# A change to a kernel

A Trainium2 kernel in Tile for eight cores. Each change is traced through the code before it is run; then its result is given, and at the end why.

## The reference

~~~python
import jax, jax.numpy as jnp
from jax import lax
import numpy as np
D_MODEL = 2048
BATCH = 1
SEQ = 1024
DEPTH = 1
GRID_W = 64
NA_HEADS = 8
NA_HEAD_DIM = 128
NA_WIDTH = NA_HEADS * NA_HEAD_DIM
NA_MAX_ROWS = 8
NA_COLS = 16
SG_GROUPS = 8
SG_GROUP_DIM = 128
SG_WIDTH = SG_GROUPS * SG_GROUP_DIM
SG_CHUNK = 128
SPLIT_WIDTHS = (NA_WIDTH, NA_WIDTH, NA_WIDTH, NA_WIDTH, SG_WIDTH, SG_WIDTH, SG_WIDTH, D_MODEL, D_MODEL)
N_IN = sum(SPLIT_WIDTHS)
SPLIT_POINTS = tuple(int(s) for s in np.cumsum(SPLIT_WIDTHS)[:-1])
RMS_EPS = 1e-6
LN_EPS = 1e-5
kernel_name = "hybrid_natten_gmlp_encoder"
def rms_norm(x, g):
    xf = x.astype(jnp.float32)
    y = xf * lax.rsqrt(jnp.mean(xf * xf, axis=-1, keepdims=True) + RMS_EPS)
    return (y * g.astype(jnp.float32)).astype(x.dtype)
def layer_norm(x, g, b):
    xf = x.astype(jnp.float32)
    mu = jnp.mean(xf, axis=-1, keepdims=True)
    xc = xf - mu
    var = jnp.mean(xc * xc, axis=-1, keepdims=True)
    y = xc * lax.rsqrt(var + LN_EPS) * g.astype(jnp.float32) + b.astype(jnp.float32)
    return y.astype(x.dtype)
def neighbourhood_attention(q, k, v, rpb, rows):
    kr = min(NA_MAX_ROWS, rows)
    col = jnp.arange(GRID_W)
    col_start = jnp.clip(col - NA_COLS // 2, 0, GRID_W - NA_COLS)
    col_idx = col_start[:, None] + jnp.arange(NA_COLS)[None, :]
    dc = col_idx - col[:, None] + (NA_COLS - 1)
    rpb_c = rpb[:, :, dc]
    scale = NA_HEAD_DIM ** -0.5
    b = q.shape[0]
    def one_row(r):
        rs = jnp.clip(r - kr // 2, 0, rows - kr)
        k_rows = lax.dynamic_slice_in_dim(k, rs, kr, axis=1)
        v_rows = lax.dynamic_slice_in_dim(v, rs, kr, axis=1)
        k_win = k_rows[:, :, col_idx]
        v_win = v_rows[:, :, col_idx]
        q_r = lax.dynamic_index_in_dim(q, r, axis=1, keepdims=False)
        dr = rs + jnp.arange(kr) - r + (NA_MAX_ROWS - 1)
        bias = rpb_c[:, dr].transpose(0, 2, 1, 3)
        s = jnp.einsum('bqhd,bkqchd->bhqkc', q_r, k_win).astype(jnp.float32) * scale
        s = s + bias[None].astype(jnp.float32)
        p = jax.nn.softmax(s.reshape(b, NA_HEADS, GRID_W, kr * NA_COLS), axis=-1)
        p = p.reshape(s.shape).astype(v.dtype)
        return jnp.einsum('bhqkc,bkqchd->bqhd', p, v_win)
    out = lax.map(one_row, jnp.arange(rows))
    return out.transpose(1, 0, 2, 3, 4)
def spatial_gating(u, v, ln_g, ln_b, w_s, b_s):
    b, t, _ = v.shape
    v = layer_norm(v, ln_g, ln_b)
    vc = v.reshape(b, t // SG_CHUNK, SG_CHUNK, SG_GROUPS, SG_GROUP_DIM)
    s = jnp.einsum('gst,bntgc->bnsgc', w_s, vc) + b_s.T[None, None, :, :, None]
    return u * s.reshape(b, t, SG_WIDTH)
def hybrid_layer(x, pre_g, post_g, w_in, rpb, ln_g, ln_b, w_s, b_s, w_pa, w_pb, w_out):
    b, t, _ = x.shape
    rows = t // GRID_W
    h = rms_norm(x, pre_g)
    proj = jnp.einsum('btd,dn->btn', h, w_in)
    q, k, v, z_a, u, vs, z_b, g_a, g_b = jnp.split(proj, SPLIT_POINTS, axis=-1)
    grid = (b, rows, GRID_W, NA_HEADS, NA_HEAD_DIM)
    y_a = neighbourhood_attention(q.reshape(grid), k.reshape(grid), v.reshape(grid), rpb, rows)
    y_a = y_a.reshape(b, t, NA_WIDTH) * jax.nn.silu(z_a)
    y_b = spatial_gating(u, vs, ln_g, ln_b, w_s, b_s) * jax.nn.silu(z_b)
    merged = (jax.nn.sigmoid(g_a) * jnp.einsum('btc,cd->btd', y_a, w_pa)
              + jax.nn.sigmoid(g_b) * jnp.einsum('btc,cd->btd', y_b, w_pb))
    out = jnp.einsum('btd,de->bte', merged, w_out)
    return x + rms_norm(out, post_g)
def setup_float32(seed: int = 0) -> dict:
    key = jax.random.key(0)
    ks = jax.random.split(key, 14)
    f32 = jnp.float32
    n = lambda k, shape: jax.random.normal(k, shape, f32)
    return {
        "x": n(ks[0], (BATCH, SEQ, D_MODEL)),
        "pre_norm_g": 1.0 + 0.02 * n(ks[1], (DEPTH, D_MODEL)),
        "post_norm_g": 1.0 + 0.02 * n(ks[2], (DEPTH, D_MODEL)),
        "w_in": n(ks[3], (DEPTH, D_MODEL, N_IN)) * D_MODEL ** -0.5,
        "na_rpb": 0.1 * n(ks[4], (DEPTH, NA_HEADS, 2 * NA_MAX_ROWS - 1, 2 * NA_COLS - 1)),
        "sg_ln_g": 1.0 + 0.02 * n(ks[5], (DEPTH, SG_WIDTH)),
        "sg_ln_b": 0.02 * n(ks[6], (DEPTH, SG_WIDTH)),
        "sg_w": n(ks[7], (DEPTH, SG_GROUPS, SG_CHUNK, SG_CHUNK)) * SG_CHUNK ** -0.5,
        "sg_b": 1.0 + 0.02 * n(ks[8], (DEPTH, SG_GROUPS, SG_CHUNK)),
        "w_proj_a": n(ks[9], (DEPTH, NA_WIDTH, D_MODEL)) * NA_WIDTH ** -0.5,
        "w_proj_b": n(ks[10], (DEPTH, SG_WIDTH, D_MODEL)) * SG_WIDTH ** -0.5,
        "w_out": n(ks[11], (DEPTH, D_MODEL, D_MODEL)) * D_MODEL ** -0.5,
    }
def reference_float32(x, pre_norm_g, post_norm_g, w_in, na_rpb, sg_ln_g, sg_ln_b, sg_w, sg_b,
              w_proj_a, w_proj_b, w_out):
    for l in range(DEPTH):
        x = hybrid_layer(x, pre_norm_g[l], post_norm_g[l], w_in[l], na_rpb[l], sg_ln_g[l],
                         sg_ln_b[l], sg_w[l], sg_b[l], w_proj_a[l], w_proj_b[l], w_out[l])
    return x
_first_inputs = setup_float32
def setup_float32(seed=0):
    import zlib
    import numpy as np
    out = dict(_first_inputs(seed))
    spreads = {}
    factors = {'post_norm_g': 31.014,
     'na_rpb': 107.651,
     'sg_ln_g': 95.514,
     'sg_ln_b': 92.795,
     'sg_b': 109.005,
     'w_proj_a': 3.451}
    for name, (base, spread) in spreads.items():
        noise = np.random.default_rng([zlib.crc32(name.encode()), seed]).standard_normal(out[name].shape)
        drawn = base * np.exp(spread * noise) if base else spread * noise
        out[name] = __import__('jax').numpy.asarray(drawn.astype(out[name].dtype))
    for name, factor in factors.items():
        out[name] = (out[name] * factor).astype(out[name].dtype)
    return out
_narrow_inputs = setup_float32
def setup_float32(seed=0):
    out = dict(_narrow_inputs(seed))
    wider = {'post_norm_g': 3.11, 'sg_ln_g': 4.63, 'sg_ln_b': 4.63, 'sg_b': 4.63}
    for name, times in wider.items():
        mean = out[name].mean()
        out[name] = (mean + times * (out[name] - mean)).astype(out[name].dtype)
    return out
_drawn_inputs = setup_float32
def setup_float32(seed=0):
    import zlib
    import numpy as np
    out = dict(_drawn_inputs(seed))
    spreads = {}
    factors = {}
    for name, (base, spread) in spreads.items():
        noise = np.random.default_rng([zlib.crc32(name.encode()), seed]).standard_normal(out[name].shape)
        drawn = base * np.exp(spread * noise) if base else spread * noise
        out[name] = __import__('jax').numpy.asarray(drawn.astype(out[name].dtype))
    for name, factor in factors.items():
        out[name] = (out[name] * factor).astype(out[name].dtype)
    return out
def setup_inputs():
    return {k: jnp.asarray(v).astype(jnp.bfloat16) for k, v in setup_float32(0).items()}
def reference(**inputs):
    out = reference_float32(**{k: v.astype(jnp.float32) for k, v in inputs.items()})
    return jax.tree.map(lambda v: v.astype(jnp.bfloat16), out)
~~~

## The kernel

This version passes the check below.

~~~python
from concourse import bass, mybir
from concourse.libnrt import PhysicalAddress
from concourse.replica_groups import get_dma_mask_from_physical, logical_to_physical_core_id
F32 = mybir.dt.float32
BF = mybir.dt.bfloat16
ALU = mybir.AluOpType
ACT = mybir.ActivationFunctionType
AX = mybir.AxisListType
GROUPS = [list(range(8))]
NEG = -1.0e30
REST = {mybir.EngineType.PE, mybir.EngineType.DVE, mybir.EngineType.Activation, mybir.EngineType.Pool}
ALL8 = ("core_a", "core_b", "hbm")
def input_shard_spec():
    return {
        "x": (None, ALL8, None),
        "post_norm_g": (None, ALL8),
        "na_rpb": (None, ALL8, None, None),
        "sg_ln_g": (None, ALL8),
        "sg_ln_b": (None, ALL8),
        "sg_w": (None, ALL8, None, None),
        "sg_b": (None, ALL8, None),
        "w_proj_a": (None, None, ALL8),
        "w_proj_b": (None, None, ALL8),
        "w_out": (None, None, ALL8),
    }
def kernel(tc, ins, outs):
    nc = tc.nc
    V, S, P, T, D = nc.vector, nc.scalar, nc.gpsimd, nc.tensor, nc.sync
    out = outs[0][0]
    x = ins["x"][0]
    w_in = ins["w_in"][0]
    from contextlib import ExitStack
    with ExitStack() as es:
        es.enter_context(tc.manual_schedule(engines={mybir.EngineType.SP}))
        cst = es.enter_context(tc.sbuf_pool(name="cst", bufs=1))
        wts = es.enter_context(tc.sbuf_pool(name="wts", bufs=1))
        act = es.enter_context(tc.sbuf_pool(name="act", bufs=1))
        shr = es.enter_context(tc.sbuf_pool(name="shr", bufs=1))
        hT = [shr.tile([128, 4096], BF, name=f"hT{p}", tag=f"hm{p}") for p in range(4)]
        rsr = shr.tile([128, 8, 129], F32, name="rsr")
        sta = shr.tile([128, 8, 8, 6], F32, name="sta")
        ya = [shr.tile([128, 8, 512], BF, name=f"ya{h}") for h in range(2)]
        yb = [shr.tile([128, 8, 512], BF, name=f"yb{h}") for h in range(2)]
        PIECES = [(0, 1), (1, 1), (2, 2), (4, 2), (6, 2), (8, 4), (12, 4)]
        def hpiece(i):
            k0, n = PIECES[i]
            return hT[k0 // 4][:, 1024 * (k0 % 4):1024 * (k0 % 4 + n)].rearrange("p (r f) -> p r f", r=8)
        def hblk(k, t0, n):
            i = max(j for j in range(7) if PIECES[j][0] <= k)
            c = 128 * (k - PIECES[i][0])
            return hpiece(i)[:, t0:t0 + n, c:c + 128]
        mg0 = [shr.tile([128, 4096], BF, name=f"mg0{b}") for b in range(2)]
        ogc = [shr.tile([128, 8, 256], BF, name=f"og{n}", tag=f"og{n}") for n in range(3)]
        st_a = shr.tile([128, 3, 8, 1], F32, name="st_a")
        xs = shr.tile([128, 8, 256], BF, name="xs")
        shared1 = [t[:] for t in hT + mg0 + ogc] + [rsr[:], sta[:], st_a[:], xs[:]] + [t[:] for t in ya + yb]
        vrows = nc.dram_tensor("v_rows", [1024, 128], BF)
        vgrps = nc.dram_tensor("v_groups", [8, 16, 8, 128], BF)
        tabd = nc.dram_tensor("rpb_table", [128, 384], BF)
        scr = nc.dram_tensor("rpb_rows", [26, 497], BF)
        with tc.collective(replica_groups=GROUPS, shared_outs=shared1, sems=23) as cc:
            sem = list(cc.sems)
            def gather(dst, src, i, pat):
                inc = cc.remote_dma_broadcast_einops(dst, src, remote_sem=sem[i], repeat=pat)
                cc.wait_inc(sem[i], inc, acquire=[dst])
            with tc.psum_pool(name="ps0", bufs=1) as ps0, tc.manual_schedule(engines=REST):
                st = act.tile([16, 128], BF, name="st", tag="ptb", bufs=2)
                xo = act.tile([128, 2048], BF, name="xo")
                for a, b in ((0, 512), (512, 1024), (1024, 2048)):
                    D.dma_start(out=xo[:, a:b], in_=x[:, a:b])
                    if a == 0:
                        D.dma_start(out=st[:], in_=ins["pre_norm_g"][0].rearrange("(a b) -> a b", b=128))
                pida = S.partition_id()
                pid = D.partition_id()
                w1 = [wts.tile([128, 4, 4, 128], BF, name=f"w1_{p}", tag=f"w1_{p}") for p in range(4)]
                def load_w1(k0, n, eng, pid, parts, eng2=None, pid2=None):
                    rows = w_in[128 * k0:128 * (k0 + n), :]
                    w = w1[k0 // 4][:, k0 % 4:k0 % 4 + n]
                    for i in parts:
                        c = 128 * pid + (5120 if i == 3 else 1024 * i)
                        eng.dma_start(out=w[:, :, i, :], in_=rows[:, bass.ds(c, 128)].rearrange("(k p) n -> p k n", p=128))
                    if n <= 2:
                        for k in range(n):
                            if eng2 is not None and k == n - 1:
                                eng, pid = eng2, pid2
                            eng.dma_start(out=w[:, k, 0:3, :],
                                          in_=rows[128 * k:128 * k + 128, bass.ds(pid * 128, 3072)].rearrange(
                                              "p (s n) -> p s n", n=1024)[:, :, 0:128])
                ident = cst.tile([128, 128], BF, name="ident")
                P.memset(ident[:], 0.0)
                P.affine_select(out=ident[:], in_=ident[:], pattern=[[-1, 128]], compare_op=ALU.not_equal,
                                fill=1.0, base=0, channel_multiplier=1)
                pidp = P.partition_id()
                zero = act.tile([128, 512], BF, name="zero", tag="pr", bufs=2)
                V.memset(zero[:], 0.0)
                ones = cst.tile([128, 128], BF, name="ones")
                V.memset(ones[:], 1.0)
                eps = cst.tile([128, 1], F32, name="eps")
                V.memset(eps[:], 1e-6)
                j1 = cst.tile([128, 1], F32, name="j1")
                S.activation(j1[:], eps[:], ACT.Sqrt)
                load_w1(0, 1, S, pida, (3,))
                mhalf = cst.tile([128, 8], F32, name="mhalf")
                V.memset(mhalf[:], -0.5)
                gT = cst.tile([128, 17], F32, name="gT")
                wT = cst.tile([128, 128], BF, name="wT")
                Tc = cst.tile([128, 128], F32, name="Tc")
                warm = ps0.tile([128, 512], F32, name="warm")
                def spin(n):
                    for _ in range(n):
                        T.matmul(warm[:], lhsT=zero[:, 0:128], rhs=zero[:], start=True, stop=True)
                spin(4)
                stp = ps0.tile([128, 16], BF, name="stp")
                T.transpose(stp[:], st[:], ident[0:16, 0:16])
                V.tensor_copy(gT[:, 0:16], stp[:])
                sq = act.tile([128, 2048], BF, name="sq", tag="ot")
                ss = act.tile([128, 4], F32, name="ss")
                ms = act.tile([128, 2], F32, name="ms")
                rmsg = act.tile([128, 129], F32, name="rmsg", tag="os")
                dg = act.tile([128, 2, 128], BF, name="dg", tag="pn", bufs=2)
                for i, (k0, n) in enumerate(PIECES):
                    tp = ps0.tile([128, 4, 128], BF, name="tp", bufs=3)
                    for b in range(n):
                        T.transpose(tp[:, b, :], xo[:, 128 * (k0 + b):128 * (k0 + b) + 128], ident[:])
                    h_ = act.tile([128, n, 128], BF, name=f"hs{i}", tag=f"hs{i - 1}" if i else "hsa")
                    V.tensor_tensor(h_[:], tp[:, 0:n, :], gT[:, k0:k0 + n].unsqueeze(2).to_broadcast([128, n, 128]),
                                    ALU.mult)
                    gather(hpiece(i), h_[:].rearrange("p a b -> p (a b)"), i if i < 6 else 22,
                           "R p f -> S p R f")
                    if i >= 2:
                        spin((1, 1, 0, 0, 1)[i - 2])
                    if i == 0:
                        P.memset(w1[0][0:1, 1:2, :, 0:1], 0.0)
                        load_w1(1, 1, D, pid, (3,), S, pida)
                        for i in range(3):
                            S.activation(sq[:, 512 * i:512 * i + 512], xo[:, 512 * i:512 * i + 512], ACT.Square,
                                         accum_out=ss[:, i:i + 1])
                    elif 1 <= i <= 3:
                        load_w1(*PIECES[i + 1], P, pidp, (3,))
                    elif i == 4:
                        load_w1(*PIECES[5], P, pidp, (3, 2, 0, 1))
                    elif i == 5:
                        load_w1(*PIECES[6], P, pidp, (3, 2, 0, 1))
                V.tensor_tensor_reduce(out=sq[:, 1536:2048], in0=xo[:, 1536:2048], in1=xo[:, 1536:2048],
                                       scale=1.0, scalar=0.0, op0=ALU.mult, op1=ALU.add, accum_out=ss[:, 3:4])
                V.tensor_reduce(ms[:, 0:1], ss[:], AX.X, ALU.add)
                S.activation(ms[:, 1:2], ms[:, 0:1], ACT.Sqrt, scale=1.0 / 2048, bias=eps[:])
                V.reciprocal(rmsg[:, 128:129], ms[:, 1:2])
                V.tensor_scalar(dg[:, 0, :], ident[:], rmsg[:, 128:129], None, ALU.mult)
                V.scalar_tensor_tensor(dg[:, 1, :], ident[:], rmsg[:, 128:129], dg[:, 0, :], ALU.mult, ALU.subtract)
                wsg = cst.tile([128, 128], BF, name="wsg")
                P.dma_start(out=wsg[:], in_=ins["sg_w"][0, 0])
                bb = cst.tile([128, 128], BF, name="bb")
                P.dma_start(out=bb[:], in_=ins["sg_ln_b"][0].partition_broadcast(128))
                bsg = cst.tile([1, 128], BF, name="bsg")
                P.dma_start(out=bsg[:], in_=ins["sg_b"][0])
                rpb = ins["na_rpb"][0, 0].flatten()
                P.dma_start(out=scr[:, 0:465], in_=rpb.partition_broadcast(26))
                P.dma_start(out=scr[:, 465:497], in_=rpb[0:32].partition_broadcast(26))
                pg = cst.tile([128, 256], BF, name="pg")
                P.dma_start(out=pg[:], in_=ins["post_norm_g"][0].partition_broadcast(128))
                lg = cst.tile([128, 1], BF, name="lg")
                P.dma_start(out=lg[:], in_=ins["sg_ln_g"][0].rearrange("(p o) -> p o", o=1))
                Gr = cst.tile([128, 16, 24], BF, name="Gr")
                D.dma_start(out=tabd[:, :].rearrange("(r c) (a b) -> r (c a) b", c=8, b=24),
                            in_=bass.AP(scr[:, :].tensor, 497 + 7 * 31 + 7, [[466, 16], [31, 128], [1, 24]]))
                wz = [wts.tile([128, 4, 3, 128], BF, name=f"wz_{p}", tag=f"wz_{p}") for p in range(4)]
                def load_wz(i):
                    for p in range(4):
                        D.dma_start(out=wz[p][:, :, i, :],
                                    in_=w_in[512 * p:512 * p + 512, bass.ds(pid * 128 + 1024 * (3, 6, 4)[i], 128)].rearrange(
                                        "(k p) n -> p k n", p=128))
                load_wz(0)
                D.dma_start(out=Gr[:].rearrange("p a b -> p (a b)"), in_=tabd[:, :])
                load_wz(1)
                G = cst.tile([128, 3, 16, 8], BF, name="G")
                Gi = cst.tile([128, 3, 16, 8], BF, name="Gi")
                mrow = cst.tile([128, 16], BF, name="mrow")
                P.memset(mrow[:], 0.0)
                P.affine_select(out=mrow[:, 0:8], in_=mrow[:, 0:8], pattern=[[8, 8]], compare_op=ALU.is_ge,
                                fill=NEG, base=39, channel_multiplier=-1)
                P.affine_select(out=mrow[:, 8:16], in_=mrow[:, 8:16], pattern=[[-8, 8]], compare_op=ALU.is_ge,
                                fill=NEG, base=-40, channel_multiplier=1)
                mct = cst.tile([128, 16, 8], F32, name="mct")
                P.memset(mct[:], NEG)
                P.affine_select(out=mct[:], in_=mct[:], pattern=[[-8, 16], [-1, 8]], compare_op=ALU.is_ge,
                                fill=0.0, base=-1, channel_multiplier=1)
                P.affine_select(out=mct[:], in_=mct[:], pattern=[[8, 16], [0, 8]], compare_op=ALU.is_ge,
                                fill=0.0, base=7, channel_multiplier=-1)
                mcol = cst.tile([128, 2, 8], F32, name="mcol")
                V.tensor_reduce(mcol[:, 0, :], mct[:].rearrange("p r c -> p c r"), AX.X, ALU.add)
                V.tensor_scalar(mcol[:, 1, :], mcol[:, 0, :], -1.0, NEG, ALU.mult, ALU.add)
                V.tensor_tensor(G[:].rearrange("p k r c -> p r k c"), Gr[:].rearrange("p r (k c) -> p r k c", k=3),
                                mrow[:].unsqueeze(2).unsqueeze(3).to_broadcast([128, 16, 3, 8]), ALU.add)
                for i in range(2):
                    V.tensor_tensor(Gi[:, 2 * i], G[:, 2 * i], mcol[:, i, :].unsqueeze(1).to_broadcast([128, 16, 8]), ALU.add)
                V.tensor_copy(Gi[:, 1], G[:, 1])
                V.tensor_copy(gT[:, 16:17], lg[:])
            qT = act.tile([128, 1024], BF, name="qT")
            kT = act.tile([128, 1024], BF, name="kT")
            rsq = act.tile([128, 8, 128], F32, name="rsq", tag="z2a")
            vn0 = act.tile([128, 8, 128], BF, name="vn0")
            vv = act.tile([128, 8, 128], BF, name="vv")
            vsf = act.tile([128, 8, 128], F32, name="vsf", tag="vsf")
            stl = act.tile([128, 8, 6], F32, name="stl")
            with tc.psum_pool(name="ps1", bufs=1, reuse_waits="tile") as ps1:
                pv = [ps1.tile([128, 2, 256], F32, name=f"pv{i}") for i in range(4)]
                pk1 = ps1.tile([128, 512], F32, name="pk1")
                pq = [ps1.tile([128, 512], F32, name=f"pq{h}") for h in range(2)]
                pk = [ps1.tile([128, 512], F32, name="pk0"), pk1]
                with tc.manual_schedule(engines={mybir.EngineType.PE}):
                    def qk_piece(k0, n, groups):
                        for s, h in groups:
                            for k in range(k0, k0 + n):
                                T.matmul((pq, pk)[s][h][:].rearrange("p (a n) -> p a n", a=4),
                                         lhsT=w1[k // 4][:, k % 4, s, :],
                                         rhs=hblk(k, 4 * h, 4), start=(k == 0), stop=(k == 15))
                    def v_piece(k0, n):
                        for t in range(8):
                            for k in range(k0, k0 + n):
                                T.matmul(pv[t // 2][:, t % 2, :], lhsT=hblk(k, t, 1)[:, 0, :],
                                         rhs=w1[k // 4][:, k % 4, 2:4, :],
                                         start=(k == 0 and t % 2 == 0), stop=(k == 15),
                                         skip_group_check=True)
                    qk_piece(0, 1, [(0, 0), (0, 1), (1, 0)])
                    v_piece(0, 1)
                    for k0, n in ((1, 1), (2, 1), (3, 1)) + tuple(PIECES[3:]):
                        v_piece(k0, n)
                        if k0 == 2:
                            for i in range(2):
                                T.matmul(pk1[:, 0:128], lhsT=ones[:], rhs=dg[:, i, :], start=(i == 0), stop=(i == 1))
                            V.tensor_copy(rmsg[:, 0:128], pk1[:, 0:128])
                            gather(rsr[:], rmsg[:], 10, "R p f -> S p R f")
                            inc = cc.remote_dma_broadcast_einops(xs[:], xo[:].rearrange("p (s e) -> p s e", s=8), remote_sem=sem[21],
                                                                 rearrange="R p S e -> S p R e")
                            cc.wait_inc(sem[21], inc, acquire=[xs[:]])
                        qk_piece(k0, n, [(0, 0), (0, 1), (1, 0)])
                        if k0 >= 2:
                            qk_piece(0 if k0 == 2 else k0, 3 if k0 == 2 else n, [(1, 1)])
                V.tensor_scalar(rsq[:], rsr[:, :, 0:128], 128 ** -0.5, None, ALU.mult)
                for i in range(4):
                    for j in range(2):
                        t = 2 * i + j
                        S.mul(vn0[:, t, :], pv[i][:, j, 0:128], rsr[:, t, 128:129])
                        V.bn_stats(stl[:, t, :], pv[i][:, j, 128:256])
                    S.copy(vsf[:, 2 * i:2 * i + 2, :], pv[i][:, :, 128:256])
                D.dma_start(out=vrows[:, :].rearrange("(a p) d -> p a d", p=128), in_=vn0[:])
                D.dma_start(out=vgrps[:, :, :, :].rearrange("g r c d -> r g (c d)"),
                            in_=vrows[:, :].rearrange("(r g c) d -> r g (c d)", g=8, c=8))
                D.dma_start(out=vv[:], in_=vgrps[:, :, :, :].rearrange("g r c d -> (r c) g d"))
                gather(sta[:].rearrange("p a b c -> p a (b c)"), stl[:].rearrange("p b c -> p (b c)"), 11, "R p f -> S p R f")
                for h in range(2):
                    a = slice(4 * h, 4 * h + 4)
                    for s in range(2):
                        qo, ko = (t[:].rearrange("p (g a s c) -> p s a g c", g=8, a=8, s=2)[:, s, a] for t in (qT, kT))
                        qi, ki = (t[h][:].rearrange("p (a s g c) -> p s a g c", a=4, s=2, g=8)[:, s] for t in (pq, pk))
                        ri = rsr[:, a, 0:128].rearrange("p a (s g c) -> p s a g c", s=2, g=8)[:, s]
                        V.tensor_tensor(qo, qi, rsq[:, a].rearrange("p a (s g c) -> p s a g c", s=2, g=8)[:, s], ALU.mult)
                        V.tensor_tensor(ko, ki, ri, ALU.mult)
            load_wz(2)
            wpa = wts.tile([128, 8, 256], BF, name="wpa")
            D.dma_start(out=wpa[:], in_=ins["w_proj_a"][0].rearrange("(k p) n -> p k n", p=128))
            wpb = wts.tile([128, 8, 256], BF, name="wpb")
            D.dma_start(out=wpb[:], in_=ins["w_proj_b"][0].rearrange("(k p) n -> p k n", p=128))
            ps2 = es.enter_context(tc.psum_pool(name="ps2", bufs=1, reuse_waits="tile"))
            def acc_tile():
                return ps2.tile([128, 512], F32, name="acc", tag="acc", bufs=4)
            def proj_in(w, i, width, h):
                ps = acc_tile()
                for k in range(16):
                    p, b = k // 4, k % 4
                    lhsT = w[p][:, b, i, :] if width == 1 else w[p][:, b, 128 * i:128 * i + 128]
                    T.matmul(ps[:].rearrange("p (a n) -> p a n", a=4), lhsT=lhsT, rhs=hblk(k, 4 * h, 4),
                             start=(k == 0), stop=(k == 15))
                return ps
            z2a = act.tile([128, 1024], F32, name="z2a", tag="z2a")
            z2b = act.tile([128, 1024], F32, name="z2b")
            uz = act.tile([128, 1024], F32, name="uz")
            def rsv(h):
                return rsr[:, 4 * h:4 * h + 4, 0:128]
            def r4(ap):
                return ap.rearrange("p (a n) -> p a n", a=4)
            def silu2(dst, ps, h):
                c = slice(512 * h, 512 * h + 512)
                V.scalar_tensor_tensor(r4(dst[:, c]), r4(ps[:]), 0.5, rsv(h), ALU.mult, ALU.mult)
                th = act.tile([128, 512], F32, name="th", tag="th", bufs=2)
                S.activation(th[:], dst[:, c], ACT.Tanh)
                V.scalar_tensor_tensor(dst[:, c], th[:], 1.0, dst[:, c], ALU.add, ALU.mult)
            def attention(g):
                k0 = max(g - 1, 0)
                nb = 3 if 0 < g < 7 else 2
                tab = G[:, 1:3] if g == 0 else G[:, 0:2] if g == 7 else Gi[:]
                n = 128 * nb
                sp = ps2.tile([128, 384], F32, name="sp")
                T.matmul(sp[:, 0:n], lhsT=qT[:, 128 * g:128 * g + 128], rhs=kT[:, 128 * k0:128 * k0 + n],
                         start=True, stop=True)
                sb = act.tile([128, 384], F32, name="sb", tag="sb", bufs=2)
                mx = act.tile([128, 4], F32, name="mx", tag="mx", bufs=2)
                V.tensor_tensor_reduce(out=sb[:, 0:n], in0=sp[:, 0:n], in1=tab.rearrange("p k r c -> p (k r c)"),
                                       scale=1.0, scalar=-3.0e38, op0=ALU.add, op1=ALU.max,
                                       accum_out=mx[:, 0:1])
                V.tensor_scalar(mx[:, 1:2], mx[:, 0:1], -1.0, None, ALU.mult)
                pr = act.tile([128, 384], BF, name="pr", tag="pr", bufs=2)
                S.activation(pr[:, 0:n], sb[:, 0:n], ACT.Exp, bias=mx[:, 1:2], accum_out=mx[:, 2:3])
                V.reciprocal(mx[:, 3:4], mx[:, 2:3])
                pn = act.tile([128, 384], BF, name="pn", tag="pn", bufs=2)
                V.tensor_scalar(pn[:, 0:n], pr[:, 0:n], mx[:, 3:4], None, ALU.mult)
                pt = ps2.tile([128, 384], BF, name="pt")
                for b in range(nb):
                    T.transpose(pt[:, 128 * b:128 * b + 128], pn[:, 128 * b:128 * b + 128], ident[:])
                ptb = act.tile([128, 384], BF, name="ptb", tag="ptb", bufs=2)
                S.copy(ptb[:, 0:n], pt[:, 0:n])
                return k0, nb, ptb
            zas = [proj_in(wz, 0, 1, h) for h in range(2)]
            for h in range(2):
                silu2(z2a, zas[h], h)
            wtp = ps2.tile([128, 128], BF, name="wtp", tag="pt")
            T.transpose(wtp[:], wsg[:], ident[:])
            V.tensor_copy(wT[:], wtp[:])
            tps = ps2.tile([128, 128], F32, name="tps", tag="op", bufs=2)
            T.matmul(tps[:], lhsT=bb[:], rhs=wT[:], start=True, stop=False)
            T.matmul(tps[:], lhsT=ones[0:1, :], rhs=bsg[:], start=False, stop=True)
            V.tensor_copy(Tc[:], tps[:])
            yos = [act.tile([128, 512], BF, name=f"yao{h}", tag=f"hs{1 + h}") for h in range(2)]
            for i in range(2):
                op = ps2.tile([128, 512], F32, name="op", bufs=2)
                for jj in range(4):
                    k0, nb, ptb = attention(4 * i + jj)
                    for b in range(nb):
                        T.matmul(op[:, 128 * jj:128 * jj + 128], lhsT=vv[:, k0 + b, :],
                                 rhs=ptb[:, 128 * b:128 * b + 128], start=(b == 0), stop=(b == nb - 1))
                for h in range(2):
                    zv, yv = (t.rearrange("p (r g c) -> p r g c", r=8, g=8)[:, :, 4 * i:4 * i + 4]
                              for t in (z2a[:, 512 * h:512 * h + 512], yos[h][:]))
                    V.tensor_tensor(yv, op[:].rearrange("p (g r c) -> p r g c", g=4, r=16)[:, 8 * h:8 * h + 8], zv, ALU.mult)
            for h in range(2):
                gather(ya[h][:], yos[h][:], 6 + h, "R p f -> S p R f")
            mv = act.tile([128, 8, 2], F32, name="mv")
            for t in range(8):
                tmp = act.tile([128, 8, 6], F32, name="tmp", tag="tmp", bufs=2)
                V.tensor_copy(tmp[:], sta[:, :, t, :])
                V.bn_aggr(mv[:, t, :], tmp[:].rearrange("p a b -> p (a b)"))
            ve = act.tile([128, 8], F32, name="ve")
            rcol = rsr[:, :, 128]
            V.tensor_tensor(ve[:], mv[:, :, 1], rcol, ALU.mult)
            V.tensor_tensor(ve[:], ve[:], rcol, ALU.mult)
            V.tensor_scalar(ve[:], ve[:], 1e-5, None, ALU.add)
            rl = act.tile([128, 8], F32, name="rl")
            P.tensor_tensor(rl[:], ve[:], mhalf[:], ALU.pow)
            V.tensor_tensor(rl[:], rl[:], rcol, ALU.mult)
            vn = act.tile([128, 8, 128], BF, name="vn")
            for t in range(8):
                V.tensor_scalar(vn[:, t, :], vsf[:, t, :], mv[:, t, 0:1], rl[:, t:t + 1], ALU.subtract, ALU.mult)
            zbs = [proj_in(wz, 1, 1, h) for h in range(2)]
            for h in range(2):
                silu2(z2b, zbs[h], h)
                P.tensor_tensor(r4(z2b[:, 512 * h:512 * h + 512]), r4(z2b[:, 512 * h:512 * h + 512]), rsv(h), ALU.mult)
            us = [proj_in(wz, 2, 1, h) for h in range(2)]
            for h in range(2):
                c = slice(512 * h, 512 * h + 512)
                V.tensor_tensor(uz[:, c], us[h][:], z2b[:, c], ALU.mult)
            for h in range(2):
                c = slice(512 * h, 512 * h + 512)
                gps = ps2.tile([128, 4, 128], F32, name="op", tag="op", bufs=2)
                for t in range(4):
                    T.matmul(gps[:, t, :], lhsT=vn[:, 4 * h + t, :], rhs=wT[:], start=True, stop=True)
                sgv = act.tile([128, 4, 128], F32, name="sgv", tag="th", bufs=2)
                V.scalar_tensor_tensor(sgv[:], gps[:], gT[:, 16:17],
                                       Tc[:].unsqueeze(1).to_broadcast([128, 4, 128]), ALU.mult, ALU.add)
                yo = act.tile([128, 512], BF, name=f"ybo{h}", tag=f"hs{3 + h}")
                V.tensor_tensor(yo[:], sgv[:].rearrange("p a b -> p (a b)"), uz[:, c], ALU.mult)
                gather(yb[h][:], yo[:], 8 + h, "R p f -> S p R f")
            wg = []
            for p in range(4):
                w = wts.tile([128, 4, 512], BF, name=f"wg_{p}", tag=f"w1_{p}")
                rows = w_in[512 * p:512 * p + 512, :]
                for i in range(2):
                    D.dma_start(
                        out=w[:, :, 256 * i:256 * i + 256],
                        in_=rows[:, bass.ds(pid * 256 + 7168 + 2048 * i, 256)].rearrange("(k p) n -> p k n", p=128),
                    )
                wg.append(w)
            wo = []
            for p in range(4):
                w = wts.tile([128, 4, 256], BF, name=f"wo_{p}", tag=f"wz_{p}")
                D.dma_start(out=w[:], in_=ins["w_out"][0][512 * p:512 * p + 512, :].rearrange("(k p) n -> p k n", p=128))
                wo.append(w)
            sg4 = [act.tile([128, 4, 512], BF, name=f"sig{h}", tag=("z2a", "vsf")[h]) for h in range(2)]
            def gate(h, i):
                ps = proj_in(wg, i, 2, h)
                th = act.tile([128, 512], F32, name="th", tag="th", bufs=2)
                V.tensor_tensor(r4(th[:]), r4(ps[:]), rsv(h), ALU.mult)
                S.activation(th[:], th[:], ACT.Tanh, scale=0.5)
                V.tensor_scalar(sg4[h][:, i, :], th[:], 1.0, 0.5, ALU.add, ALU.mult)
            def merge(h, b, send):
                pa = acc_tile()
                for r in range(8):
                    T.matmul(pa[:], lhsT=wpa[:, r, 128 * b:128 * b + 128], rhs=ya[h][:, r, :],
                             start=(r == 0), stop=(r == 7))
                m1 = act.tile([128, 512], F32, name="m1", tag="th", bufs=2)
                V.tensor_tensor(m1[:], pa[:], sg4[h][:, b, :], ALU.mult)
                m2 = act.tile([128, 512], F32, name="m2", tag="sb", bufs=2)
                mo = act.tile([128, 512], BF, name=f"mo{h}{b}", tag=f"hs{1 + 2 * h + b}")
                w = 512 // len(send)
                for i, (dst, sm_) in enumerate(send):
                    c = slice(w * i, w * i + w)
                    pb = acc_tile()
                    for r in range(8):
                        T.matmul(pb[:, 0:w], lhsT=wpb[:, r, 128 * b:128 * b + 128], rhs=yb[h][:, r, c],
                                 start=(r == 0), stop=(r == 7))
                    V.tensor_tensor(m2[:, c], pb[:, 0:w], sg4[h][:, 2 + b, c], ALU.mult)
                    V.tensor_tensor(mo[:, c], m1[:, c], m2[:, c], ALU.add)
                    gather(dst, mo[:, c], sm_, "R p f -> S p R f")
            def r8(ap):
                return ap.rearrange("p (r f) -> p r f", r=8)
            def project(n, mgs):
                po = ps2.tile([128, 256], F32, name="acc", tag="acc", bufs=4)
                for b in range(2):
                    for r in range(8):
                        kb = 2 * r + b
                        T.matmul(po[:], lhsT=mgs[b](r), rhs=wo[kb // 4][:, kb % 4, :],
                                 start=(b == 0 and r == 0), stop=(b == 1 and r == 7))
                return po
            ogf, fin, lsem = {}, [], []
            def ev_a(n, po, st, sm_):
                s1 = act.tile([128, 1], F32, name="s1", tag="s1", bufs=4)
                junk = act.tile([128, 256], BF, name="junk", tag="pr", bufs=2)
                S.activation(junk[:], po[:], ACT.Square, accum_out=s1[:])
                gather(st, s1[:], sm_, "R p f -> S p R f")
                ogf[n] = act.tile([128, 256], F32, name="ogf", tag="ogf", bufs=3)
                V.tensor_tensor(ogf[n][:], po[:], pg[:], ALU.mult)
            def to_first(dst, src, sm_, last):
                for arm in tc.SwitchCoreId([mybir.EngineType.Pool, mybir.EngineType.SP], n=128):
                    r = arm.logical % 8
                    chip = arm.logical - r
                    first = PhysicalAddress.from_phys(logical_to_physical_core_id(chip))
                    cc.remote_dma(dst[:, r, :], src, remote_sem=sem[sm_], pid=first.pnc, routing_id=first.rid,
                                  dma_engine_mask=get_dma_mask_from_physical(arm.pa.phys, first.phys),
                                  local_sem=lsem[0])
                    if last:
                        n = bin(get_dma_mask_from_physical(arm.pa.phys, first.phys)).count("1")
                        cc.wait_inc(lsem[0], n * last, acquire_for_writing=[f[:] for f in fin[-last:]],
                                    block_collective=True)
                    if r == 0:
                        total = sum(bin(get_dma_mask_from_physical(logical_to_physical_core_id(chip + q),
                                                                   first.phys)).count("1") for q in range(8))
                        cc.wait_inc(sem[sm_], total, acquire=[dst])
                        yield
            def ev_b(n, st, on_pool):
                sm = act.tile([128, 3], F32, name="sm", tag="sm", bufs=4)
                V.tensor_reduce(sm[:, 0:1], st[:, :, 0], AX.X, ALU.add)
                if on_pool:
                    V.tensor_scalar(sm[:, 1:2], sm[:, 0:1], 1.0 / 2048, 1e-6, ALU.mult, ALU.add)
                    P.tensor_tensor(sm[:, 2:3], sm[:, 1:2], mhalf[:, 0:1], ALU.pow)
                else:
                    S.activation(sm[:, 1:2], sm[:, 0:1], ACT.Sqrt, scale=1.0 / 2048, bias=eps[:])
                    V.reciprocal(sm[:, 2:3], sm[:, 1:2])
                f = act.tile([128, 256], BF, name="fin", tag="fin", bufs=8)
                fin.append(f)
                V.scalar_tensor_tensor(f[:], ogf[n][:], sm[:, 2:3], xs[:, n, :], ALU.mult, ALU.add)
            def ev_c(n, dst, sm_, last=0):
                for _ in to_first(dst, fin[n][:], sm_, last):
                    D.dma_start(out=out[128 * n:128 * n + 128, :], in_=dst.rearrange("p r e -> p (r e)"))
            def mg0s(n):
                return [lambda r, b=b: r8(mg0[b][:])[:, r, 128 * n:128 * n + 128] for b in range(2)]
            lsem.append(sem[20])
            sta_ap = [st_a[:, n] for n in range(3)]
            with tc.manual_schedule(engines=REST):
                for i in range(4):
                    gate(0, i)
                for b in range(2):
                    merge(0, b, [(r8(mg0[b][:]), 12 + b)])
                gate(1, 0)
                gate(1, 1)
                for n in range(3):
                    po = project(n, mg0s(n))
                    if n:
                        ev_b(n - 1, sta_ap[n - 1], True)
                    ev_a(n, po, sta_ap[n], 14 + n)
                    if n:
                        ev_c(n - 1, ogc[n - 1][:], 17 + n - 1)
                gate(1, 2)
                ev_b(2, sta_ap[2], True)
                ev_c(2, ogc[2][:], 19, 3)
                gate(1, 3)
                junk0 = act.tile([128, 1], F32, name="junk0")
                S.activation(junk0[:], sg4[1][:, 3, 0:1], ACT.Sqrt)
        mg1 = [shr.tile([128, 4096], BF, name=f"mg1{b}", tag=f"hm{b}") for b in range(2)]
        og34 = shr.tile([128, 2, 8, 256], BF, name="og34", tag="hm2")
        og5 = shr.tile([128, 8, 256], BF, name="og5", tag="hm3")
        og67 = [shr.tile([128, 8, 256], BF, name=f"og{n}", tag=f"og{n - 6}") for n in (6, 7)]
        st_b = shr.tile([128, 5, 8, 1], F32, name="st_b")
        with tc.collective(replica_groups=GROUPS, shared_outs=[t[:] for t in mg1 + og67] + [og34[:], og5[:], st_b[:]],
                           sems=14) as cc:
            sem = list(cc.sems)
            lsem[0] = sem[13]
            mg11 = [mg1[1][:, 0:2048], mg1[1][:, 2048:4096]]
            def mg1s(n):
                i = n - 4
                return [lambda r: r8(mg1[0][:])[:, r, 128 * i:128 * i + 128],
                        lambda r: r8(mg11[i // 2])[:, r, 128 * (i % 2):128 * (i % 2) + 128]]
            stb_ap = {n: st_b[:, n - 3] for n in range(3, 8)}
            dsts = {3: og34[:, 0], 4: og34[:, 1], 5: og5[:], 6: og67[0][:], 7: og67[1][:]}
            with tc.manual_schedule(engines=REST):
                merge(1, 0, [(r8(mg1[0][:]), 0)])
                merge(1, 1, [(r8(mg11[0]), 1), (r8(mg11[1]), 2)])
                for n in range(3, 8):
                    po = project(n, mg0s(3) if n == 3 else mg1s(n))
                    if n > 3:
                        ev_b(n - 1, stb_ap[n - 1], False)
                    ev_a(n, po, stb_ap[n], n)
                    if n > 3:
                        ev_c(n - 1, dsts[n - 1], n + 4)
                ev_b(7, stb_ap[7], False)
                ev_c(7, dsts[7], 12, 5)
~~~

## The check

Each version is built for the chip and then run in the instruction-level simulator with its race detector on. The run must end, and the outputs must be finite and agree with the reference within bounds. A version can fail by a data race, a semaphore race, a deadlock, NaN or inf, wrong values, a read of memory that it has not written, or a refusal by the build. The simulator fills memory that was never written with NaN and refuses most reads of bytes that still belong to an earlier tile. Tile gives a tile its slot at its first write; tiles of one tag take their slots in the order in which the code first writes them, while other ready work may be reordered; a deadlock over slots is found when the kernel is built.

## Change 1, to the kernel above

~~~diff
--- before.py
+++ after.py
@@ -41,12 +41,12 @@
         sta = shr.tile([128, 8, 8, 6], F32, name="sta")
         ya = [shr.tile([128, 8, 512], BF, name=f"ya{h}") for h in range(2)]
         yb = [shr.tile([128, 8, 512], BF, name=f"yb{h}") for h in range(2)]
-        PIECES = [(0, 1), (1, 1), (2, 2), (4, 2), (6, 2), (8, 4), (12, 4)]
+        PIECES = [(0, 1), (1, 1), (2, 1), (3, 1), (4, 2), (6, 2), (8, 4), (12, 4)]
         def hpiece(i):
             k0, n = PIECES[i]
             return hT[k0 // 4][:, 1024 * (k0 % 4):1024 * (k0 % 4 + n)].rearrange("p (r f) -> p r f", r=8)
         def hblk(k, t0, n):
-            i = max(j for j in range(7) if PIECES[j][0] <= k)
+            i = max(j for j in range(8) if PIECES[j][0] <= k)
             c = 128 * (k - PIECES[i][0])
             return hpiece(i)[:, t0:t0 + n, c:c + 128]
         mg0 = [shr.tile([128, 4096], BF, name=f"mg0{b}") for b in range(2)]
@@ -58,7 +58,7 @@
         vgrps = nc.dram_tensor("v_groups", [8, 16, 8, 128], BF)
         tabd = nc.dram_tensor("rpb_table", [128, 384], BF)
         scr = nc.dram_tensor("rpb_rows", [26, 497], BF)
-        with tc.collective(replica_groups=GROUPS, shared_outs=shared1, sems=23) as cc:
+        with tc.collective(replica_groups=GROUPS, shared_outs=shared1, sems=24) as cc:
             sem = list(cc.sems)
             def gather(dst, src, i, pat):
                 inc = cc.remote_dma_broadcast_einops(dst, src, remote_sem=sem[i], repeat=pat)
@@ -73,13 +73,13 @@
                 pida = S.partition_id()
                 pid = D.partition_id()
                 w1 = [wts.tile([128, 4, 4, 128], BF, name=f"w1_{p}", tag=f"w1_{p}") for p in range(4)]
-                def load_w1(k0, n, eng, pid, parts, eng2=None, pid2=None):
+                def load_w1(k0, n, eng, pid, parts, rest=True, eng2=None, pid2=None):
                     rows = w_in[128 * k0:128 * (k0 + n), :]
                     w = w1[k0 // 4][:, k0 % 4:k0 % 4 + n]
                     for i in parts:
                         c = 128 * pid + (5120 if i == 3 else 1024 * i)
                         eng.dma_start(out=w[:, :, i, :], in_=rows[:, bass.ds(c, 128)].rearrange("(k p) n -> p k n", p=128))
-                    if n <= 2:
+                    if n <= 2 and rest:
                         for k in range(n):
                             if eng2 is not None and k == n - 1:
                                 eng, pid = eng2, pid2
@@ -125,22 +125,25 @@
                     h_ = act.tile([128, n, 128], BF, name=f"hs{i}", tag=f"hs{i - 1}" if i else "hsa")
                     V.tensor_tensor(h_[:], tp[:, 0:n, :], gT[:, k0:k0 + n].unsqueeze(2).to_broadcast([128, n, 128]),
                                     ALU.mult)
-                    gather(hpiece(i), h_[:].rearrange("p a b -> p (a b)"), i if i < 6 else 22,
+                    gather(hpiece(i), h_[:].rearrange("p a b -> p (a b)"), i if i < 6 else 16 + i,
                            "R p f -> S p R f")
                     if i >= 2:
-                        spin((1, 1, 0, 0, 1)[i - 2])
+                        spin((1, 0, 1, 0, 0, 1)[i - 2])
                     if i == 0:
                         P.memset(w1[0][0:1, 1:2, :, 0:1], 0.0)
-                        load_w1(1, 1, D, pid, (3,), S, pida)
+                        load_w1(1, 1, D, pid, (3,), True, S, pida)
                         for i in range(3):
                             S.activation(sq[:, 512 * i:512 * i + 512], xo[:, 512 * i:512 * i + 512], ACT.Square,
                                          accum_out=ss[:, i:i + 1])
-                    elif 1 <= i <= 3:
+                    elif i == 1:
+                        load_w1(2, 1, P, pidp, (3,))
+                        load_w1(3, 1, P, pidp, (3,), False)
+                    elif i == 2:
+                        load_w1(3, 1, P, pidp, ())
+                    elif i == 3 or i == 4:
                         load_w1(*PIECES[i + 1], P, pidp, (3,))
-                    elif i == 4:
-                        load_w1(*PIECES[5], P, pidp, (3, 2, 0, 1))
-                    elif i == 5:
-                        load_w1(*PIECES[6], P, pidp, (3, 2, 0, 1))
+                    elif i == 5 or i == 6:
+                        load_w1(*PIECES[i + 1], P, pidp, (3, 2, 0, 1))
                 V.tensor_tensor_reduce(out=sq[:, 1536:2048], in0=xo[:, 1536:2048], in1=xo[:, 1536:2048],
                                        scale=1.0, scalar=0.0, op0=ALU.mult, op1=ALU.add, accum_out=ss[:, 3:4])
                 V.tensor_reduce(ms[:, 0:1], ss[:], AX.X, ALU.add)
@@ -224,7 +227,7 @@
                                          skip_group_check=True)
                     qk_piece(0, 1, [(0, 0), (0, 1), (1, 0)])
                     v_piece(0, 1)
-                    for k0, n in ((1, 1), (2, 1), (3, 1)) + tuple(PIECES[3:]):
+                    for k0, n in ((1, 1), (2, 1), (3, 1)) + tuple(PIECES[4:]):
                         v_piece(k0, n)
                         if k0 == 2:
                             for i in range(2):
~~~

### Trace

1. The diff, hunk by hunk.
 - `PIECES` goes from 7 to 8 entries: `(2, 2)` becomes `(2, 1), (3, 1)`. `hblk` uses `range(8)`.
 - `sems=23` becomes 24.
 - `load_w1` gains `rest=True` before `eng2`, and `if n <= 2 and rest`.
 - The gather semaphore becomes `i if i < 6 else 16 + i`; the spin tuple has six entries.
 - The call for k=1 passes `True`. The load chain for i=1..6 is rewritten (tags `w1_0`..`w1_3`).
 - The matmul loop takes `PIECES[4:]`.
 - By implication, the tags `hs{i-1}` now reach `hs6`.

2. Indexing of the gathered activations. `hpiece(2)`: k0=2, n=1 gives `hT[0][:, 2048:3072]` as [128, 8, 128]. `hpiece(3)` gives `hT[0][:, 3072:4096]`. `hpiece(4)`: k0=4 gives `hT[1][:, 0:2048]`, [128, 8, 256]. `hpiece(7)`: k0=12, n=4 gives all of `hT[3]`. In `hblk`, k=3 picks i=3, c=0; k=5 picks i=4, c=128; k=15 picks i=7, c=384. `range(8)` covers the last entry; a stale 7 would have sent k=12 to piece 6. Sixteen blocks, each in exactly one piece, no overlap.

3. Does the source match the destination? `h_` is `[128, n, 128]`, flattened to n·128 columns, and the pattern repeats it over 8 cores. For i=2 that is 128 columns into [128, 8, 128], the shape that pieces 0 and 1 already use. The order inside a row is (block, token), as `c = 128 * (k - PIECES[i][0])` expects.

4. Semaphores, counted: pieces 0..5 use 0..5; piece 6 uses 16+6=22; piece 7 uses 16+7=23. The other users in this collective are 6, 7 (`ya`), 8, 9 (`yb`), 10 (`rsr`), 11 (`sta`), 12, 13 (`mg0`), 14..16 (`st_a`), 17..19 (`ogc`), 20 (`lsem`), 21 (`xs`). All 24 are distinct, and 23 is the last index of a 24-long list. Had the old `else 22` stayed, two gathers would have shared 22; it did not stay. Each piece has its own `cc.wait_inc(sem[i], inc, acquire=[dst])`, so a DMA completing out of order on another engine cannot satisfy the wrong wait. One more semaphore is small against the 256 on the core, of which some are reserved.

5. Loop variable: the i==0 branch contains `for i in range(3)`, which leaves i at 2. Could it then fall into `elif i == 2`? The elif chain is evaluated once, and the gather and spin for that trip precede it. The outer loop rebinds i to 1 next.

6. `load_w1` arguments. `load_w1(0, 1, S, pida, (3,))` takes rest=True, eng2=None. `load_w1(1, 1, D, pid, (3,), True, S, pida)` puts S in `eng2` and pida in `pid2`; without the `True`, S would have become `rest`. Part 3 goes on D, parts 0..2 on S with `pida`, the register of that engine. P calls use `pidp`, read on P.

7. Is every weight block written before the PE reads it?
 - k=0, 1 as in step 6.
 - i=1: `load_w1(2, 1, P, pidp, (3,))` writes `w1[0][:, 2, 3]`, then `[:, 2, 0:3]`; `load_w1(3, 1, ..., (3,), False)` writes `w1[0][:, 3, 3]` only.
 - i=2: `load_w1(3, 1, P, pidp, ())`: no parts, n=1, rest True, so `w1[0][:, 3, 0:3]`. Rows are 384..511.
 - i=3: `PIECES[4]`=(4,2): part 3 for two blocks, then 0:3 for each. i=4: (6,2) likewise.
 - i=5: (8,4), parts 3,2,0,1. i=6: (12,4), the same. i=7: nothing left.
 All 16 blocks × 4 parts are written once, and no column is left for the NaN fill. The PE program comes later in code, so Tile sees the RAW edges. The `P.memset` touches only k=1.

8. Spin: i=2..7 index 0..5 of six entries; no IndexError. It writes `warm` only, from `zero`.

9. PE loop. `((1,1),(2,1),(3,1)) + PIECES[4:]` adds (4,2),(6,2),(8,4),(12,4): k=1..15, after k=0 ahead of the loop. With the old `[3:]`, k=3 would have been accumulated twice; the slice moved. Group (1,1) runs `qk_piece(0, 3)` at k0==2, then k=3, 4..15: start at k=0, stop at 15. The `dg` sum in `pk1` is copied to `rmsg` before `qk_piece(0, 3, [(1, 1)])` overwrites it, as the code order and Tile's tracking on that tile give.

10. PSUM in `ps0`: `tp` keeps three 1 KiB tiles in three banks, plus `warm` and `stp`: five of eight. Only `tp[:, 0:n, :]` is read, and n blocks are transposed into it.

11. Slots of `h_`: i=2→hs1, 3→hs2, 4→hs3, 5→hs4, 6→hs5, 7→hs6. The later users `yao` (hs1, hs2), `ybo` (hs3, hs4) and `mo` (hs1..hs4) set 1024 B each on hs1..hs4. Each is first written after its `h_` in code order, and Tile's release waits for the gather's read. That release depends on earlier gathers alone, so no slot cycle appears.

12. Space: hs6 is new, 1024 B. Totals per partition, 32 B padding.
 - `shr`: 32768+4128+1536+32768 (`ya`,`yb`)+16384+12288+96+4096+160=104224.
 - `wts`: 16384+12288+8192=36864.
 - `cst`: 5696.
 - `act`: ptb 1536, xo 4096, pr 2048, ot 4096, ss/ms 64, os 544, pn 1536, hsa/hs0 512, hs1..hs6 6144, qT/kT 4096, z2a 4096, vn0/vv 4096, vsf 4096, stl 192, z2b/uz 8192, th 4096, sb 4096, mx 64, mv 64, tmp 384, ve/rl 64, vn 2048, s1/sm 256, ogf 3072, fin 4096, junk0 32 = 63616.
 Sum 210400 B. The Trainium skill's SBUF page puts usable space near 208 KiB, which leaves about 2,400 B. Close, but it fits on this count.

13. Weighing: every constant tied to the piece count (range, semaphore rule, spin tuple, slice, load chain) moved together. The riskiest new access is the PE read of `w1[0][:, 3, 0:3]`, split over two trips; `load_w1(3, 1, P, pidp, ())` closes it. What remains is the SBUF margin and a builder limit not visible here. The forecast is a pass.

Verdict before the run: it passes the check (chance of passing: 88 in 100).

### Result

The version passed the check.

## Why change 1 passed

A near version gave wrong values:

~~~text
AssertionError: relative error 1.475767e-01 > 2e-2
assert 0.1475767454748382 < 0.02
~~~

From that version to this one:

~~~diff
--- before.py
+++ after.py
@@ -228,5 +228,5 @@
                     qk_piece(0, 1, [(0, 0), (0, 1), (1, 0)])
                     v_piece(0, 1)
-                    for k0, n in ((1, 1), (2, 1), (3, 1)) + tuple(PIECES[3:]):
+                    for k0, n in ((1, 1), (2, 1), (3, 1)) + tuple(PIECES[4:]):
                         v_piece(k0, n)
                         if k0 == 2:
~~~

The easiest break was the matmul schedule, which hard-codes `((1, 1), (2, 1), (3, 1))` and then appends a slice of `PIECES`. Splitting `(2, 2)` into `(2, 1), (3, 1)` moves the entry that starts at k=4 from index 3 to index 4. `tuple(PIECES[4:])` keeps the appended part at (4, 2), (6, 2), (8, 4), (12, 4), so k=0..15 each occur once in every accumulation.

The near version kept `PIECES[3:]`, which here starts with (3, 1). Block 3 then runs twice through `v_piece(k0, n)` and `qk_piece(k0, n, ...)`. Since `start` is true only at k=0, the second trip adds to the bank. The Trainium skill's PSUM page states that rule: a matmul without `first_mm` adds where the written bit is set. The q, k, v and gating-norm inputs, projections of 16 blocks, then count block 3 twice. Nothing is unwritten or unordered, so the run ends finite, and the only message is the relative error 0.1476 against 0.02.

The deciding rule comes from the code: each k once per sum. Other count-bound places moved too, among them `range(8)` in `hblk`, and `16 + i` with `sems=24`, giving the last piece index 23.

On a chip. No chip run of this version is shown, and a pass in the simulator leaves that open.

The trace in hindsight. The forecast was right. Step 9 decided it: it predicted that with the old slice "k=3 would have been accumulated twice", and the near version's wrong values fit that. Recounted: 24 distinct semaphores, six spin entries for i=2..7, 16 weight blocks of four parts each, and 210400 B with about 2,400 B left. The pass settles the doubt left in step 13, the SBUF margin and an unseen builder limit.

To carry over. When a list of pieces is split, check every consumer that hard-codes a prefix and slices the rest: write out the full run of k and see that each block enters each accumulation exactly once.
